# A change to a kernel

A Trainium2 kernel in raw Bass. Each change is traced through the code before it is run; then its result is given, and at the end why.

## The inputs

From the reference program:

~~~python
D_MODEL = 1024
BATCH = 1
SEQ = 128
DEPTH = 2
DEC_BATCH = 1
DEC_SEQ = 512
PAST_LEN = 128
GRID_W = 64
Q_BLOCK = 128
HEAD_DIM = 64
ROPE_BASE = 10000.0
EPS = 1e-6
NEG_INF = -1e30
A_HEADS = 4
A_QK = 32
A_V = 64
B_HEADS = 4
B_KV = 2
WINDOW = 128
C_HEADS = 4
C_KV = 2
D_HEADS = 4
D_Q_LORA = 256
D_KV_LORA = 128
D_NOPE = 64
D_ROPE = 32
D_V = 64
D_QK = D_NOPE + D_ROPE
N_BRANCH = 4
BRANCH_W = 256
PEER_HEADS = 8
PEER_KEYS = 128
PEER_EXPERTS = PEER_KEYS * PEER_KEYS
PEER_QDIM = 256
PEER_HALF = PEER_QDIM // 2
PEER_TOPK = 16
PEER_CHUNK = 128
IN_SIZES = (A_HEADS * 2 * A_QK, A_HEADS * 2 * A_QK, A_HEADS * A_V,
            B_HEADS * HEAD_DIM, B_KV * HEAD_DIM, B_KV * HEAD_DIM,
            C_HEADS * HEAD_DIM, C_KV * HEAD_DIM, C_KV * HEAD_DIM,
            D_Q_LORA, D_KV_LORA, D_ROPE, N_BRANCH * D_MODEL)
IN_COLS = sum(IN_SIZES)
kernel_name = 'hybrid_diffusion_prefix_trunk_step'
~~~

The reference program's inputs, by name, type and shape:

~~~text
x_prompt: float32 [1, 128, 1024]
x_sample: float32 [1, 512, 1024]
c: float32 [1, 1024]
cache_a_k: float32 [1, 2, 128, 4, 2, 32]
cache_a_v: float32 [1, 2, 128, 4, 64]
cache_b_k: float32 [1, 2, 128, 2, 64]
cache_b_v: float32 [1, 2, 128, 2, 64]
cache_c_k: float32 [1, 2, 128, 2, 64]
cache_c_v: float32 [1, 2, 128, 2, 64]
cache_d_ckv: float32 [1, 2, 128, 128]
cache_d_krope: float32 [1, 2, 128, 32]
c_ctx: float32 [1024]
ada_w: float32 [2, 1024, 6144]
ada_b: float32 [2, 6144]
norm1_g: float32 [2, 1024]
norm2_g: float32 [2, 1024]
w_in: float32 [2, 1024, 6304]
a_lam: float32 [2, 4, 32]
a_qk_g: float32 [2, 2, 32]
a_subln_g: float32 [2, 64]
b_sink: float32 [2, 4]
b_qk_g: float32 [2, 2, 64]
c_qk_g: float32 [2, 2, 64]
d_qnorm_g: float32 [2, 256]
d_kvnorm_g: float32 [2, 128]
w_d_qb: float32 [2, 256, 384]
w_d_kvb: float32 [2, 128, 512]
d_qk_g: float32 [2, 2, 96]
w_branch: float32 [2, 4, 256, 1024]
w_out: float32 [2, 1024, 1024]
peer_wq: float32 [2, 1024, 2048]
peer_subkeys: float32 [2, 8, 2, 128, 128]
peer_u: float32 [2, 16384, 1024]
peer_v: float32 [2, 16384, 1024]
~~~

## The kernel

This version passes the check below. Parts that the changes do not touch are left out, as marked.

~~~python
import math
from contextlib import ExitStack
import numpy as np
import concourse.bass as bass
from concourse import mybir
F32 = mybir.dt.float32
F32R = mybir.dt.float32r
U32 = mybir.dt.uint32
ALU = mybir.AluOpType
ACT = mybir.ActivationFunctionType
AX = mybir.AxisListType
P = 128
D = 1024
DC = D // P
DEPTH = 2
LAT, CTX, PAST = 512, 128, 128
TOK = LAT + CTX
KEYS = LAT + PAST + CTX
NEWK = LAT + PAST
TILES = TOK // P
# ... lines 21 to 24 left out
A_QK, HD, D_QK, D_NOPE, D_ROPE = 32, 64, 96, 64, 32
HEADS = 4
SCALE = {"A": A_QK ** -0.5, "B": HD ** -0.5, "C": HD ** -0.5, "D": D_QK ** -0.5}
PH, PK, TOPK = 8, 128, 16
SUB = 2 * PH
E1 = PK
AHEAD, BESIDE = 8, 4
# ... lines 32 to 48 stand in the diff
G_AQ, G_AK, G_BQ, G_BK, G_CQ, G_CK = range(128, 134)
G_QA, G_CKV, G_DQ, G_DK, G_SUB = 134, 136, 137, 138, 139
G_LAM, G_SINK, G_LINIT, G_LREST = 140, 268, 272, 273
G_ALL = 274
# ... lines 53 to 59 left out
        self.tensor, self.at, self.end = tensor, start, size
# ... lines 61 to 70 left out
EARLY = TILES * PER_TILE
LATE = E1 - EARLY
# ... lines 73 to 75 left out
def build(nc, xT, csT, consts, trig, vecs, ada, wfm, wv, wdq, wkv, wgate, wout, wq, subk, uT, vtab,
# ... lines 77 to 93 left out
    NBAR = 9
    with ExitStack() as ctx:
        def sb(name, shape, dt=F32):
            return ctx.enter_context(nc.sbuf_tensor(name, shape, dt))
        def sem(name):
            return ctx.enter_context(nc.semaphore(name))
        XT = sb("XT", [P, DC, TOK])
        HT = sb("HT", [P, DC, TOK])
        HR = sb("HR", [P, 2, DC, TOK], F32R)
        UR = sb("UR", [P, 2, 2, D], F32R)
        WR = sb("WR", [P, RING, SLOT])
        CN = sb("CN", [P, C_ALL])
        GN = sb("GN", [P, G_ALL])
        MD = sb("MD", [P, 96])
        CS = sb("CS", [P, 16])
# ... lines 109 to 114 left out
        HB = sb("HB", [P, 4, 2, TOK], F32R)
        GT = sb("GT", [P, 4, TOK])
        HW = sb("HW", [P, 4, TOK])
        PS = ctx.enter_context(nc.psum_tensor("PS", [P, 8, 512], F32))
        PF = PS[:, :, :].rearrange("p a b -> p (a b)")
        def bank(b, n=512, parts=P):
            return PF[0:parts, 512 * b:512 * b + n]
# ... lines 122 to 125 left out
        band = {"prev": CN[:, C_PREV:C_PREV + P], "next": CN[:, C_NEXT:C_NEXT + P]}
        iota = CN[:, C_IOTA:C_IOTA + P]
# ... lines 128 to 133 stand in the diff
        MX, NM_, SU, RC, ES = (SM[:, 104 + 8 * i:112 + 8 * i] for i in range(5))
        a = Arena(AR, 0, AF)
# ... lines 136 to 162 left out
        NSQ, NSTD, NRS = n_.take(DC, TOK), n_.take(TOK), n_.take(TOK)
# ... lines 164 to 176 left out
        AC = HT
        bar, layer_free = sem("phase_ends"), sem("layer_free")
        c_in, l_in, x_in = sem("consts_in"), sem("layer_in"), sem("x_in")
        w_in = [sem(f"weights_in{k}") for k in range(RING)]
        w_used = sem("weights_used")
        cs_ready, mod_copied, lam_sum, lam_exp = sem("cs_ready"), sem("mod_copied"), sem("lam_sum"), sem("lam_exp")
        cs_sig = sem("cs_sig")
        sq_ready, ss_ready, std_ready = sem("norm_squares"), sem("norm_sums"), sem("norm_std")
        pj_ready, y_ready, qs_ready, qstd_ready = sem("proj_ready"), sem("raw_ready"), sem("head_sums"), sem("head_std")
        yn_ready, rot_ready, t1_ready, rope_done = sem("normed"), sem("rotated"), sem("cos_part"), sem("rope_done")
        v_out = sem("v_out")
        st_out = sem("states_out")
        s_ready, nm_ready, exp_done, p_ready = sem("scores"), sem("neg_max"), sem("exp_done"), sem("probs")
        t_ready, pt_ready, pv_done, o_done = sem("probs_turned"), sem("probs_t_out"), sem("pv_done"), sem("heads_out")
        sub_sq, sub_ss, sub_std = sem("sub_squares"), sem("sub_sums"), sem("sub_std")
        g_ready, sg_ready, gm_free = sem("gate_ready"), sem("sigmoid_ready"), sem("gated")
        wo_done, q_done = sem("residual_added"), sem("peer_q_out")
        sc_ready, s_evac, cm_ready, ce_ready, tk_ready = (sem(n) for n in (
# ... lines 195 to 200 stand in the diff
        u_in = [sem(f"u_in{k}") for k in range(2)]
        v_in, g_in = [sem(f"v_in{k}") for k in range(2)], [sem(f"g_in{k}") for k in range(2)]
        u_used, ge_done, h_ready, o_ready, ac_done = (sem(n) for n in (
            "u_used", "gelu_done", "gated_gelu", "expert_sums", "expert_sums_added"))
        a_out, a_in = ([sem(f"{n}{k}") for k in range(2)] for n in ("activations_stored", "activations_in"))
        y_out = sem("y_out")
# ... lines 207 to 218 left out
        def phase_end(eng, l, n):
            eng.drain().then_inc(bar, 1)
            eng.wait_ge(bar, l * (4 * NBAR) + 4 * (n + 1))
            settled(eng)
# ... lines 223 to 228 left out
        def _(sp):
            sp.dma_start(CN[:, :], consts).then_inc(c_in, 16)
            sp.dma_start(CS[:, :], csT).then_inc(c_in, 16)
            sp.dma_start(XT[:, :, :], xT).then_inc(x_in, 16)
            def load(l, n, dst, src):
                sp.wait_ge(w_used, l * BLOCKS + (n + 1))
                sp.dma_start(dst, src).then_inc(w_in[n % RING], 16)
# ... lines 236 to 256 stand in the diff
                        sp.dma_start(WR[:, k, 0:SLOT], wgate[l, i * RING + k]).then_inc(w_in[k], 16)
                for n in range(N_WOUT):
                    load(l, B_WOUT + n, WR[:, (B_WOUT + n) % RING, 0:D], wout[l, n])
                for n in range(N_WQ):
                    if n == RING:
                        sp.wait_ge(bar, l * (4 * NBAR) + 4 * 6)
                        sp.dma_start(SK[:, :, :], subk[l]).then_inc(l_in, 16)
                    load(l, B_WQ + n, WR[:, (B_WQ + n) % RING, 0:D], wq[l, n])
                def load_u(i, step, n):
                    sp.wait_ge(u_split, l * E1 + i * step + (n + 1))
# ... lines 267 to 278 left out
                def late(i, first, last):
                    for k in range(4):
                        if not last or k < 2:
                            load_u(i, 4, first + EARLY + k + 2)
                        if k == 0:
                            sp.wait_ge(bar, l * (4 * NBAR) + 4 * 8)
                        if k % 2 == 0:
                            sp.wait_ge(o_ready, l * (4 * E1) + i * 16 + (4 * first + 4 * k + 8))
                            sp.dma_start(GT[:, k:k + 2, :], pair(gates, i, k, first + EARLY)).then_inc(g_in[k // 2], 16)
                        load_v(i, first + k, first + EARLY + k)
                with sp.Fori(0, LATE // 4 - 1) as i:
                    late(i, 0, False)
                late(0, LATE - 4, True)
# ... lines 292 to 298 stand in the diff
            sp.wait_ge(layer_free, DEPTH + 1)
            sp.dma_start(yT, XT[:, :, :]).then_inc(y_out, 16)
            sp.wait_ge(y_out, 16)
            sp.wait_ge(st_out, 48 * DEPTH)
        @block.tensor
        def _(pe):
            for _ in range(RING):
                pe.nop().then_inc(w_used, 1)
# ... lines 307 to 322 left out
            def halves(l, n):
                m = SPLIT_NO[n]
                pe.wait_ge(split, l * N_SPLIT + (m + 1))
                return lambda w, c: UR[:, m % 2, w, c * P:(c + 1) * P]
            def of_h(h, c, lo, hi):
# ... lines 328 to 334 stand in the diff
                    pe.wait_ge(sq_ready, l * (2 * DC) + (which * DC + c + 1))
                    last = both(cols(0), ones, lambda lo, hi: NSQ[:, c, lo:hi], c == 0, c == DC - 1)
                last.then_inc(ss_ready, 1)
            def project(l, n):
# ... lines 339 to 342 left out
                if kind == "dq":
# ... lines 344 to 350 left out
                    last.then_inc(w_used if j == HEADS - 1 else pj_ready, 1)
                elif kind == "dk":
                    w = weights(l, B_KV)
                    both(cols(base, D_QK), w[:, j * D_QK:(j + 1) * D_QK], lambda lo, hi: KT[:, 4, lo:hi], True, False, KEYS)
                    both(cols(base, D_QK), sel_kr, lambda lo, hi: KR[0:D_ROPE, lo:hi], False, True, KEYS).then_inc(pj_ready, 1)
# ... lines 356 to 361 stand in the diff
                kind, _ = items[n]
                if n not in norm_no:
# ... lines 364 to 404 left out
            def scores(l, u):
                br, j, t, hh = units[u]
                h = 2 * j + hh
                for g in maps_of[u]:
# ... lines 409 to 416 left out
                    else:
                        rows = slice(64 * (h // 2), 64 * (h // 2) + 64)
                        b = 2 if br == "B" else 4
                        q, k = QT[rows, b + h % 2, qcols(t)], KT[rows, 2 if br == "B" else 3, :]
                    at = 1024 * (g % 2)
                    for lo, hi in key_spans(br, t):
                        last = pe.matmul(PF[:, at:at + hi - lo], q, k[:, lo:hi], start=True, stop=True)
                        at += hi - lo
                    last.then_inc(s_ready, 1)
            def turn(l, u):
                br, j, t, hh = units[u]
                pe.wait_ge(p_ready, l * NU + (u + 1))
                if u >= 1:
                    pe.wait_ge(pt_ready, l * NU + u)
                for i in range(len(key_tiles(br, t))):
                    last = pe.transpose(PF[:, 2048 + P * i:2048 + P * i + P], PB[:, u % 3, 0, P * i:P * i + P], ident)
                last.then_inc(t_ready, 1)
            def weigh(l, u):
                br, j, t, hh = units[u]
# ... lines 436 to 444 left out
                out = PF[64 * hh:64 * hh + 64, 3072 + 512 * (u // 2 % 2):3072 + 512 * (u // 2 % 2) + P]
                for i, kt in enumerate(tiles):
                    last = pe.matmul(out, v(kt), PT[:, u % 2, P * i:P * i + P], start=i == 0, stop=i == len(tiles) - 1)
                last.then_inc(pv_done, 1)
            pe.wait_ge(c_in, 32)
# ... lines 450 to 464 stand in the diff
                    if s == N_FM:
                        values(l)
# ... lines 467 to 474 left out
                d_values(l)
                phase_end(pe, l, 1)
# ... lines 477 to 482 stand in the diff
                        weigh(l, s - 3)
                phase_end(pe, l, 2)
                for j in range(2):
                    pe.wait_ge(sub_sq, l * 2 + (j + 1))
                    both(cols(1024 * j), grp64, lambda lo, hi: HSQ[:, j, lo:hi], True, True).then_inc(sub_ss, 1)
# ... lines 488 to 494 stand in the diff
                            last = split_product(cols(1024 * (k % 2)), lambda w, c: UR[:, (SPLIT_NO[B_GATE] + k) % 2, w, c * P:(c + 1) * P],
                                                 c, c == 0, c == DC - 1, of_h, TWO)
                        last.then_inc(g_ready, 1)
# ... lines 498 to 500 left out
                        last.then_inc(w_used, 1)
                pe.wait_ge(gm_free, l * N_GATE + (N_GATE + 2))
                for n in range(N_WOUT):
# ... lines 504 to 509 left out
                    last.then_inc(w_used, 1)
                phase_end(pe, l, 4)
                norm(l, 1)
                phase_end(pe, l, 5)
                for n in range(N_WQ):
                    part = halves(l, B_WQ + n)
# ... lines 516 to 521 stand in the diff
                pe.wait_ge(l_in, l * 96 + 96)
                for t in range(TILES):
# ... lines 524 to 529 left out
                def u_chunk(i, step, n, c):
                    if c == 0:
                        pe.wait_ge(u_split, l * E1 + i * step + (n + 3))
                        pe.wait_ge(ge_done, l * E1 + i * step + (n + 1))
                    last = split_product(cols(1024 * (n % 2)), lambda w, c: UR[:, n % 2, w, c * P:(c + 1) * P],
                                         c, c == 0, c == DC - 1, of_h, TWO)
# ... lines 536 to 549 stand in the diff
                            pe.wait_ge(hot_ready, l * (32 * TILES) + i * BATCHES + (32 * t + m + 1))
                            pe.wait_ge(g_evac, l * (32 * TILES) + i * BATCHES + (32 * t + m + 1))
                            for k in range(4):
                                last = pe.matmul(bank(5 + b)[:, P * k:P * k + P], HOT[:, b, 2 * k, :], HOT[:, b, 2 * k + 1, :],
# ... lines 554 to 578 left out
        def _(act):
# ... lines 580 to 585 left out
            nc.scalar.activation(SM[:, 144:160], CS[:, :], ACT.Sigmoid).then_inc(cs_sig, 1)
            act.wait_ge(x_in, 16)
            def norm(l, which):
                for c in range(DC):
# ... lines 590 to 595 stand in the diff
                kind, j = items[n]
                base = 1024 * (n % 2)
                if n < N_FM or (kind, j) == ("dq", HEADS - 1):
                    used(l, B_FM + n if n < N_FM else B_DQ)
                else:
                    act.wait_ge(pj_ready, l * (2 * HEADS - 1) + (j + 1 if kind == "dq" else HEADS + j))
                if kind == "kr":
                    nc.scalar.copy(KR[0:D_ROPE, 0:LAT], PF[0:D_ROPE, base:base + LAT])
                    nc.scalar.copy(KR[0:D_ROPE, NEWK:KEYS], PF[0:D_ROPE, base + LAT:base + TOK]).then_inc(y_ready, 1)
# ... lines 605 to 615 left out
            def std(l, n):
# ... lines 617 to 624 left out
                nc.scalar.activation(STD[0:parts, n % 2, 0:w], PF[0:parts, 2048:2048 + w], ACT.Sqrt, bias=eps[0:parts],
                                     scale=1.0 / size).then_inc(qstd_ready, 1)
            def exps(l, u):
# ... lines 628 to 630 left out
                for g in maps_of[u]:
# ... lines 632 to 637 left out
                    nc.scalar.activation(PB[:, u % 3, maps[g][1], 0:n], PF[:, 1024 * (g % 2):1024 * (g % 2) + n], ACT.Exp,
                                         bias=NM_[:, s], scale=SCALE[br], accum_out=SU[:, s]).then_inc(exp_done, 1)
            def turned(l, u):
# ... lines 641 to 645 left out
                nc.scalar.copy(PT[:, u % 2, 0:n], PF[:, 2048:2048 + n]).then_inc(pt_ready, 1)
            def heads(l, g):
                br, j, t, _ = units[2 * g]
                act.wait_ge(pv_done, l * NU + (2 * g + 2))
                nc.scalar.copy(OUT[:, 2 * "ABCD".index(br) + j, qcols(t)], bank(6 + g % 2, P)).then_inc(o_done, 1)
            def sigmoid(l, i, k):
                act.wait_ge(g_ready, l * N_GATE + i * 4 + (k + 1))
                act.wait_ge(gm_free, l * N_GATE + i * 4 + (k + 1))
# ... lines 654 to 660 stand in the diff
                nc.scalar.copy(UR[:, m % 2, 0, :], WR[:, n % RING, 0:D]).then_inc(hi_ready, 1)
            with act.Fori(0, DEPTH) as l:
# ... lines 663 to 671 stand in the diff
                    if s == N_FM:
                        for n in range(2, N_V):
                            high(l, B_V + n)
                        used(l, B_V + N_V - 1)
                        for t in range(TILES):
                            nc.scalar.copy(VT[:, t if t < 4 else 5, :], bank(t if t < 4 else 7)).then_inc(v_out, 1)
# ... lines 678 to 688 left out
                for s in range(NU + 4):
                    if s < NU:
                        exps(l, s)
                    if 2 <= s < NU + 2:
# ... lines 693 to 698 stand in the diff
                for j in range(2):
                    act.wait_ge(sub_ss, l * 2 + (j + 1))
                    nc.scalar.activation(HSTD[:, j, :], PF[:, 1024 * j:1024 * j + TOK], ACT.Sqrt, bias=eps,
                                         scale=1.0 / HD).then_inc(sub_std, 1)
# ... lines 703 to 716 stand in the diff
                        sigmoid(l, i, k)
                for k in range(4):
# ... lines 719 to 729 stand in the diff
                        high(l, B_WQ + n + 2)
                    nc.scalar.copy(PQ[:, n, :], PF[:, 1024 * (n % 4):1024 * (n % 4) + TOK]).then_inc(q_done, 1)
                def high_u(i, step, n):
                    act.wait_ge(u_in[n % 2], l * (8 * E1) + i * (8 * step) + 16 * (n // 2 + 1))
                    act.wait_ge(u_used, l * E1 + i * step + (n + 1))
                    nc.scalar.copy(UR[:, n % 2, 0, :], WR[:, n % 2, 0:D]).then_inc(uh_ready, 1)
                def gelu(dst, i, step, n):
                    act.wait_ge(u_used, l * E1 + i * step + (n + 3))
                    nc.scalar.activation(dst, PF[:, 1024 * (n % 2):1024 * (n % 2) + TOK], ACT.Gelu).then_inc(ge_done, 1)
                def early(i, n):
                    high_u(i, 2, n + 2)
                    act.wait_ge(a_out[n % 2], l * (8 * EARLY) + i * 16 + 16 * (n // 2 + 1))
                    gelu(AS[:, n % 2, :], i, 2, n)
                    act.wait_ge(ge_done, l * E1 + i * 2 + (n + 3))
                    act.dma_start(early_rows[i * 2 + n], AS[:, n % 2, :]).then_inc(a_out[n % 2], 16)
                high_u(0, 0, 0)
                high_u(0, 0, 1)
                for t in range(TILES):
# ... lines 748 to 750 left out
                    nc.scalar.copy(SS[:, t % 2, :], PF[:, 0:2048]).then_inc(s_evac, 1)
# ... lines 752 to 755 left out
                    settled(act)
                phase_end(act, l, 6)
# ... lines 758 to 774 stand in the diff
                        for m in range(BATCHES):
                            act.wait_ge(gmm_done, l * (32 * TILES) + i * BATCHES + (32 * t + m + 3))
                            nc.scalar.copy(GB[:, :, bass.ds(i * HALF + 4 * m, 4)],
                                           bank(5 + m % 2).rearrange("p (t e) -> p e t", t=4)).then_inc(g_evac, 1)
# ... lines 779 to 808 left out
        def _(dve):
# ... lines 810 to 813 left out
            for _ in range(2):
                dve.nop().then_inc(gm_free, 1)
                dve.nop().then_inc(ac_done, 1)
            dve.wait_ge(c_in, 32)
            dve.wait_ge(cs_sig, 1)
            nc.vector.tensor_tensor(CS[:, :], CS[:, :], SM[:, 144:160], ALU.mult).then_inc(cs_ready, 1)
            dve.wait_ge(x_in, 16)
            def norm(l, which):
# ... lines 822 to 840 stand in the diff
                        "ckv": lambda: KT[:, 4, :], "qa": lambda: QA[:, j, :],
                        "dq": lambda: DQ[0:D_QK, j, :], "dk": lambda: DK[0:D_QK, j, :]}[kind]()
            def head_norm(l, n):
# ... lines 844 to 847 left out
                gcol = {"aq": G_AQ, "ak": G_AK, "bq": G_BQ, "bk": G_BK, "cq": G_CQ, "ck": G_CK, "qa": G_QA + 1,
# ... lines 849 to 874 left out
            def maxima(l, u):
                br, j, t, hh = units[u]
                for g in maps_of[u]:
                    s = slice(g % 8, g % 8 + 1)
                    n = P * len(key_tiles(br, t))
                    at = 1024 * (g % 2)
# ... lines 881 to 932 left out
            with dve.Fori(0, DEPTH) as l:
# ... lines 934 to 937 left out
                nc.vector.tensor_tensor(GSUB, GN[:, G_SUB:G_SUB + 1], GN[:, G_LREST:G_LREST + 1], ALU.mult)
                dve.drain()
                nc.vector.reduce_sum(LAMS, lamp, AX.X).then_inc(lam_sum, 1)
                dve.wait_ge(lam_exp, l + 1)
# ... lines 942 to 959 stand in the diff
                        head_norm(l, s - 1)
                    if s >= 2:
                        rope(l, s - 2)
                phase_end(dve, l, 1)
                for s in range(NU + 1):
                    if s < NU:
# ... lines 966 to 971 stand in the diff
                    nc.vector.reciprocal(HRS[:, j, :], HSTD[:, j, :])
                    dve.drain()
                    nc.vector.scalar_tensor_tensor(OUT[:, j, :], OUT[:, j, :], GSUB, HRS[:, j, :], ALU.mult, ALU.mult)
                phase_end(dve, l, 3)
                with dve.Fori(0, DC) as i:
                    for k in range(4):
                        dve.wait_ge(sg_ready, l * N_GATE + i * 4 + (k + 1))
                        dve.wait_ge(w_used, l * BLOCKS + i * 4 + (RING + B_GATE + k + 1))
# ... lines 980 to 982 left out
                        else:
                            nc.vector.tensor_tensor(GM[:, k % 2, :], SG[:, k % 2, :], br, ALU.mult)
                            dve.drain()
                            nc.vector.tensor_tensor(YS[:, i, :], YS[:, i, :], GM[:, k % 2, :], ALU.add).then_inc(gm_free, 1)
                for n in range(N_WOUT):
                    dve.wait_ge(w_used, l * BLOCKS + (RING + B_WOUT + n + 1))
                    for g, (lo, hi) in enumerate(((0, LAT), (LAT, TOK))):
                        last = nc.vector.scalar_tensor_tensor(XT[:, n, lo:hi], PF[:, 1024 * (n % 2) + lo:1024 * (n % 2) + hi],
                                                              MD4[:, 2, n, g:g + 1], XT[:, n, lo:hi], ALU.mult, ALU.add)
                    last.then_inc(wo_done, 1)
# ... lines 993 to 998 stand in the diff
                c1, c2 = (x.rearrange("p (h k) -> p h k", h=PH) for x in (S1, S2))
# ... lines 1000 to 1048 left out
                def gate_and_add(i, m0, activations):
                    for k in range(4):
                        activations(i, k)
                        if k % 2 == 0:
                            dve.wait_ge(g_in[k // 2], l * (4 * E1) + i * 16 + (4 * m0 + 16))
                        nc.vector.tensor_tensor(HW[:, k, :], HW[:, k, :], GT[:, k, :], ALU.mult)
                        dve.drain()
                        if k % 2 == 0:
                            dve.wait_ge(o_ready, l * (4 * E1) + i * 16 + (4 * (m0 + k) + 8))
                        nc.vector.tensor_copy(HB[:, k, 0, :], HW[:, k, :])
                        dve.drain()
                        nc.vector.tensor_tensor(HB[:, k, 1, :], HW[:, k, :], HB[:, k, 0, :].bitcast(F32), ALU.subtract).then_inc(h_ready, 1)
                    for half in range(2):
                        dve.drain()
                        for d in range(DC):
                            dve.wait_ge(o_ready, l * (4 * E1) + i * 16 + (4 * m0 + 16 + 8 * half + d + 1))
                            nc.vector.tensor_tensor(AC[:, d, :], AC[:, d, :], PF[:, 2048 + 1024 * (d % 2):2048 + 1024 * (d % 2) + TOK],
# ... lines 1066 to 1078 stand in the diff
                        nc.vector.scalar_tensor_tensor(XT[:, c, lo:hi], AC[:, c, lo:hi], MD4[:, 5, c, g:g + 1],
                                                       XT[:, c, lo:hi], ALU.mult, ALU.add)
                phase_end(dve, l, 8)
                dve.drain().then_inc(layer_free, 1)
        @block.gpsimd
        def _(pool):
# ... lines 1085 to 1088 left out
            def low(dst, src, high, sem_):
                nc.gpsimd.tensor_tensor(dst, src, high.bitcast(F32), ALU.subtract).then_inc(sem_, 1)
            def low_block(l, n):
                m = SPLIT_NO[n]
# ... lines 1093 to 1099 stand in the diff
                    r = rope_no[n]
                    parts = D_QK if kind in ("dq", "dk") else P
                    tab = {"a": 0, "b": 1, "c": 1, "d": 2}[kind[0]]
                    pool.wait_ge(yn_ready, l * NN + (norm_no[n] + 1))
                    if r >= 2:
# ... lines 1105 to 1112 stand in the diff
                    if s == N_FM:
                        for n in range(2, N_V):
# ... lines 1115 to 1130 stand in the diff
                    low(UR[:, n % 2, 1, :], WR[:, n % 2, 0:D], UR[:, n % 2, 0, :], u_split)
                def low_v(i, m):
                    pool.wait_ge(vh_ready, l * E1 + i * 4 + (m + 1))
                    low(VR[:, m % 4, 1, :], WR[:, 2 + m % 2, 0:D], VR[:, m % 4, 0, :], v_split)
# ... lines 1135 to 1204 left out
def kernel(**inputs):
# ... lines 1206 to 1217 left out
    ada, wfm, wv, wdq, wkv, wgate, wout, wq, vecs, subk = ([] for _ in range(10))
# ... lines 1219 to 1263 left out
    ins = dict(xT=xT, csT=csT, consts=make_consts(), trig=make_trig(), vecs=np.stack(vecs), ada=np.stack(ada),
               wfm=np.stack(wfm), wv=np.stack(wv), wdq=np.stack(wdq), wkv=np.stack(wkv), wgate=np.stack(wgate),
# ... lines 1266 to 1287 left out
~~~

## The check

Each version is built for the chip and then run in the instruction-level simulator with its race detector on. The run must end, and the outputs must be finite and agree with the reference within bounds. A version can fail by a data race, a semaphore race, a deadlock, NaN or inf, wrong values, a read of memory that it has not written, or a refusal by the build. The simulator fills memory that was never written with NaN and refuses most reads of bytes that still belong to an earlier tile.

## Change 1, to the kernel above

~~~diff
--- before.py
+++ after.py
@@ -32,17 +32,22 @@
 PER_TILE = AHEAD + BESIDE
 RING = 4
 SLOT = 1280
-N_ADA, N_FM, N_V, N_GATE, N_WOUT, N_WQ = 48, 14, 4, 32, 8, 16
-B_FM = N_ADA
+N_ADA1, N_ADA2, N_FM, N_V, N_GATE, N_WOUT, N_WQ = 16, 32, 14, 4, 32, 8, 16
+N_ADA = N_ADA1 + N_ADA2
+B_FM = N_ADA1
 B_V = B_FM + N_FM
 B_DQ = B_V + N_V
 B_KV = B_DQ + 1
-B_GATE = B_KV + 1
+B_ADA2 = B_KV + 1
+B_GATE = B_ADA2 + N_ADA2
 B_WOUT = B_GATE + N_GATE
 B_WQ = B_WOUT + N_WOUT
 BLOCKS = B_WQ + N_WQ
-assert BLOCKS % RING == 0 and B_GATE % RING == 0
-PER_SLOT = BLOCKS // RING
+assert BLOCKS % RING == 0 and B_GATE % RING == 0 and B_ADA2 % RING == 0
+def loads(n):
+    pairs = sum(m % RING == n % RING for m in [*range(N_ADA1), *range(B_ADA2, B_GATE)] if m < n)
+    return n // RING - (pairs if n % 2 else 0)
+PER_SLOT = [loads(BLOCKS + k) for k in range(RING)]
 SPLIT_NO = {n: i for i, n in enumerate([*range(B_FM, B_DQ), *range(B_GATE, B_WOUT), *range(B_WQ, BLOCKS)])}
 N_SPLIT = len(SPLIT_NO)
 G_ADAB, G_N1, G_N2 = 0, 96, 112
@@ -128,6 +133,7 @@
         sel_kr = CN[0:D_ROPE, C_SEL:C_SEL + D_QK]
         iota16 = CN[:, C_I16:C_I16 + 16]
         eps = CN[:, C_EPS:C_EPS + 1]
+        MOD2 = PF[:, 2560 + 256:2560 + 264]
         MD4 = MD[:, :].rearrange("p (w c g) -> p w c g", w=6, c=DC)
         SC = SM[:, 0:32].rearrange("p (n c g) -> p n c g", n=2, c=DC)
         LAMP, LAMS, LAME, NLAM, GSUB = SM[:, 32:96], SM[:, 96:98], SM[:, 98:100], SM[:, 100:101], SM[:, 101:102]
@@ -195,6 +201,7 @@
             "sub_scores", "sub_scores_out", "chosen_minus_max", "chosen_exp", "choice_ready"))
         tr_ready, ewt_ready, hot_ready, gmm_done, g_evac, gd_out = (sem(n) for n in (
             "choice_turned", "choice_t_out", "one_hots", "gates_spread", "gates_copied", "gates_stored"))
+        ht_ready, hs_ready, hh_ready, hr_ready = sem("h_scaled"), sem("h_shifted"), sem("h_high"), sem("h_parts")
         hi_ready, split = sem("high_parts"), sem("blocks_split")
         ss_out, ss_in = [sem(f"sub_scores_stored{k}") for k in range(2)], sem("sub_scores_in")
         uh_ready, vh_ready, u_split, v_split = (sem(n) for n in ("u_high", "v_high", "u_split", "v_split"))
@@ -236,21 +243,29 @@
             with sp.Fori(0, DEPTH) as l:
                 sp.wait_ge(layer_free, l + 1)
                 sp.dma_start(GN[:, :], vecs[l]).then_inc(l_in, 16)
-                with sp.Fori(0, N_ADA // RING) as i:
-                    for k in range(RING):
-                        sp.wait_ge(w_used, l * BLOCKS + i * RING + (k + 1))
-                        sp.dma_start(WR[:, k, 0:D], ada[l, i * RING + k]).then_inc(w_in[k], 16)
-                sp.wait_ge(bar, l * (4 * NBAR) + 4)
+                def load_ada(i, k, first, at):
+                    sp.wait_ge(w_used, l * BLOCKS + i * RING + (at + k + 2))
+                    sp.dma_start(WR[:, k:k + 2, 0:D], ada[l, bass.ds(i * RING + (first + k), 2)].rearrange("a b t -> b a t")
+                                 ).then_inc(w_in[k], 16)
+                with sp.Fori(0, N_ADA1 // RING) as i:
+                    for k in (0, 2):
+                        load_ada(i, k, 0, 0)
+                for n in range(RING):
+                    load(l, B_FM + n, WR[:, (B_FM + n) % RING, 0:D], wfm[l, n])
+                sp.wait_ge(hr_ready, l * (2 * DC) + DC)
                 sp.dma_start(TG[:, :, :], trig).then_inc(l_in, 16)
                 sp.dma_start(KT[:, :, LAT:NEWK], cache_k[l]).then_inc(l_in, 16)
                 sp.dma_start(KR[0:D_ROPE, LAT:NEWK], cache_kr[l]).then_inc(l_in, 16)
                 sp.dma_start(VT[:, 4, :], cache_v[l]).then_inc(l_in, 16)
-                for n in range(N_FM):
+                for n in range(RING, N_FM):
                     load(l, B_FM + n, WR[:, (B_FM + n) % RING, 0:D], wfm[l, n])
                 for n in range(N_V):
                     load(l, B_V + n, WR[:, (B_V + n) % RING, 0:D], wv[l, n])
                 load(l, B_DQ, WR[:, B_DQ % RING, 0:2 * HEADS * D_QK], wdq[l])
                 load(l, B_KV, WR[:, B_KV % RING, 0:HEADS * (D_QK + HD)], wkv[l])
+                with sp.Fori(0, N_ADA2 // RING) as i:
+                    for k in (0, 2):
+                        load_ada(i, k, N_ADA1, B_ADA2)
                 with sp.Fori(0, N_GATE // RING) as i:
                     for k in range(RING):
                         sp.wait_ge(w_used, l * BLOCKS + i * RING + (B_GATE + k + 1))
@@ -292,7 +307,7 @@
                 with sp.Fori(0, EARLY // 4) as i:
                     for k in range(4):
                         if k % 2 == 0:
-                            sp.wait_ge(o_ready, l * (4 * E1) + i * 16 + (4 * LATE + 4 * k + 8))
+                            sp.wait_ge(h_ready, l * E1 + i * 4 + (LATE + k + 2))
                             sp.dma_start(GT[:, k:k + 2, :], pair(gates, i, k, 0)).then_inc(g_in[k // 2], 16)
                             sp.dma_start(HW[:, k:k + 2, :], pair(early_rows, i, k, 0)).then_inc(a_in[k // 2], 16)
                         load_v(i, LATE + k, k)
@@ -328,7 +343,7 @@
                 return HR[:, h, c, lo:hi]
             TWO = ((0, 512), (512, TOK))
             def weights(l, n):
-                pe.wait_ge(w_in[n % RING], l * (16 * PER_SLOT) + 16 * (n // RING + 1))
+                pe.wait_ge(w_in[n % RING], l * (16 * PER_SLOT[n % RING]) + 16 * (loads(n) + 1))
                 return WR[:, n % RING, :]
             def norm(l, which):
                 for c in range(DC):
@@ -356,6 +371,8 @@
                 else:
                     part = halves(l, B_FM + n)
                     for c in range(DC):
+                        if n == 0:
+                            pe.wait_ge(hr_ready, l * (2 * DC) + (c + 1))
                         last = split_product(cols(base), part, c, c == 0, c == DC - 1, of_h, TWO)
                     last.then_inc(w_used, 1)
             def head_sums(l, n):
@@ -450,15 +467,18 @@
             pe.wait_ge(cs_ready, 1)
             with pe.Fori(0, DEPTH) as l:
                 norm(l, 0)
-                with pe.Fori(0, N_ADA // RING) as i:
+                def modulation(i, k, at, out):
+                    if k % 2 == 0:
+                        pe.wait_ge(w_in[k], l * (16 * PER_SLOT[k]) + i * 16 + 16 * (at // RING + 1))
+                    if k == 0:
+                        pe.wait_ge(mod_copied, l * (N_ADA // RING) + i + (1 if at == 0 else N_ADA1 // RING + 1))
+                    for c in range(DC):
+                        last = pe.matmul(out[:, 2 * k:2 * k + 2], WR[:, k, c * P:(c + 1) * P], CS[:, 2 * c:2 * c + 2],
+                                         start=c == 0, stop=c == DC - 1)
+                    last.then_inc(w_used, 1)
+                with pe.Fori(0, N_ADA1 // RING) as i:
                     for k in range(RING):
-                        pe.wait_ge(w_in[k], l * (16 * PER_SLOT) + i * 16 + 16)
-                        if k == 0:
-                            pe.wait_ge(mod_copied, l * (N_ADA // RING) + i + 1)
-                        for c in range(DC):
-                            last = pe.matmul(bank(7, 8)[:, 2 * k:2 * k + 2], WR[:, k, c * P:(c + 1) * P], CS[:, 2 * c:2 * c + 2],
-                                             start=c == 0, stop=c == DC - 1)
-                        last.then_inc(w_used, 1)
+                        modulation(i, k, 0, bank(7, 8))
                 phase_end(pe, l, 0)
                 pe.wait_ge(l_in, l * 96 + 80)
                 for s in range(NI + 2):
@@ -477,6 +497,8 @@
                 for s in range(NU + 3):
                     if s < NU:
                         scores(l, s)
+                    if s % 2 == 0 and 0 <= (s - 4) // 2 < N_ADA2:
+                        modulation((s - 4) // 2 // RING, (s - 4) // 2 % RING, B_ADA2, MOD2)
                     if 2 <= s < NU + 2:
                         turn(l, s - 2)
                     if s >= 3:
@@ -488,7 +510,7 @@
                 phase_end(pe, l, 3)
                 with pe.Fori(0, DC) as i:
                     for k in range(4):
-                        pe.wait_ge(w_in[k], l * (16 * PER_SLOT) + i * 16 + 16 * (B_GATE // RING + 1))
+                        pe.wait_ge(w_in[k], l * (16 * PER_SLOT[k]) + i * 16 + 16 * (loads(B_GATE + k) + 1))
                         pe.wait_ge(gm_free, l * N_GATE + i * 4 + (k + 1))
                         pe.wait_ge(split, l * N_SPLIT + i * 4 + (SPLIT_NO[B_GATE] + k + 1))
                         for c in range(DC):
@@ -516,6 +538,8 @@
                     if n >= 4:
                         pe.wait_ge(q_done, l * N_WQ + (n - 3))
                     for c in range(DC):
+                        if n == 0:
+                            pe.wait_ge(hr_ready, l * (2 * DC) + (DC + c + 1))
                         last = split_product(cols(1024 * (n % 4)), part, c, c == 0, c == DC - 1, of_h, TWO)
                     last.then_inc(w_used, 1)
                 pe.wait_ge(q_done, l * N_WQ + N_WQ)
@@ -536,14 +560,18 @@
                     if c == DC - 1:
                         last.then_inc(u_used, 1)
                 for t in range(TILES):
-                    with pe.Fori(0, AHEAD // 2) as i:
+                    with pe.Fori(0, AHEAD // 2 - 1) as i:
                         for k in range(2):
                             for c in range(DC):
                                 u_chunk(i, 2, PER_TILE * t + k, c)
+                    for c in range(DC):
+                        u_chunk(0, 0, PER_TILE * t + AHEAD - 2, c)
                     pe.wait_ge(tk_ready, l * TILES + (t + 1))
                     for i in range(3):
                         last = pe.transpose(PF[:, 2048 + P * i:2048 + P * i + P], EW[:, i, :], ident)
                     last.then_inc(tr_ready, 1)
+                    for c in range(DC):
+                        u_chunk(0, 0, PER_TILE * t + AHEAD - 1, c)
                     with pe.Fori(0, 2) as i:
                         for m in range(BATCHES):
                             b = m % 2
@@ -590,6 +618,17 @@
                     nc.scalar.activation(NSQ[:, c, :], XT[:, c, :], ACT.Square).then_inc(sq_ready, 1)
                 act.wait_ge(ss_ready, l * 2 + (which + 1))
                 nc.scalar.activation(NSTD, PF[:, 0:TOK], ACT.Sqrt, bias=eps, scale=1.0 / D).then_inc(std_ready, 1)
+            def high_h(l, which):
+                for c in range(DC + 1):
+                    if c < DC:
+                        act.wait_ge(ht_ready, l * (2 * DC) + (which * DC + c + 1))
+                        for g, span in enumerate((slice(0, LAT), slice(LAT, TOK))):
+                            last = nc.scalar.activation(HT[:, c, span], HT[:, c, span], ACT.Identity, bias=MD4[:, 3 * which, c, g:g + 1],
+                                                        scale=1.0)
+                        last.then_inc(hs_ready, 1)
+                    if c >= 1:
+                        act.wait_ge(hs_ready, l * (2 * DC) + (which * DC + c))
+                        nc.scalar.copy(HR[:, 0, c - 1, :], HT[:, c - 1, :]).then_inc(hh_ready, 1)
             def used(l, n):
                 act.wait_ge(w_used, l * BLOCKS + (RING + n + 1))
             def raw(l, n):
@@ -654,7 +693,7 @@
                 nc.scalar.activation(SG[:, k % 2, :], PF[:, 1024 * (k % 2):1024 * (k % 2) + TOK], ACT.Sigmoid).then_inc(sg_ready, 1)
             def high(l, n):
                 m = SPLIT_NO[n]
-                act.wait_ge(w_in[n % RING], l * (16 * PER_SLOT) + 16 * (n // RING + 1))
+                act.wait_ge(w_in[n % RING], l * (16 * PER_SLOT[n % RING]) + 16 * (loads(n) + 1))
                 before = [x for x in SPLIT_NO if SPLIT_NO[x] == m - 2]
                 if before:
                     used(l, before[0])
@@ -663,9 +702,10 @@
                 norm(l, 0)
                 act.wait_ge(lam_sum, l + 1)
                 nc.scalar.activation(LAME, LAMS, ACT.Exp).then_inc(lam_exp, 1)
-                phase_end(act, l, 0)
                 high(l, B_FM)
                 high(l, B_FM + 1)
+                phase_end(act, l, 0)
+                high_h(l, 0)
                 for s in range(NI + 1):
                     if s < N_FM:
                         high(l, B_FM + s + 2)
@@ -693,6 +733,14 @@
                         turned(l, s - 2)
                     if s >= 4 and (s - 4) % 2 == 1:
                         heads(l, (s - 4) // 2)
+                def high_gate(i, k):
+                    m = SPLIT_NO[B_GATE] + k
+                    act.wait_ge(w_in[k % 4], l * (16 * PER_SLOT[k % 4]) + i * 16 + 16 * (loads(B_GATE + k) + 1))
+                    if k >= 2:
+                        act.wait_ge(g_ready, l * N_GATE + i * 4 + (k - 1))
+                    nc.scalar.copy(UR[:, m % 2, 0, :], WR[:, k % 4, 0:D]).then_inc(hi_ready, 1)
+                for k in range(2):
+                    high_gate(0, k)
                 phase_end(act, l, 2)
                 for j in range(2):
                     nc.scalar.activation(HSQ[:, j, :], OUT[:, j, :], ACT.Square).then_inc(sub_sq, 1)
@@ -703,14 +751,6 @@
                 act.wait_ge(st_out, l * 48 + 48)
                 settled(act)
                 phase_end(act, l, 3)
-                def high_gate(i, k):
-                    m = SPLIT_NO[B_GATE] + k
-                    act.wait_ge(w_in[k % 4], l * (16 * PER_SLOT) + i * 16 + 16 * (B_GATE // RING + k // 4 + 1))
-                    if k >= 2:
-                        act.wait_ge(g_ready, l * N_GATE + i * 4 + (k - 1))
-                    nc.scalar.copy(UR[:, m % 2, 0, :], WR[:, k % 4, 0:D]).then_inc(hi_ready, 1)
-                for k in range(2):
-                    high_gate(0, k)
                 with act.Fori(0, DC - 1) as i:
                     for k in range(4):
                         high_gate(i, k + 2)
@@ -719,11 +759,12 @@
                     if k < 2:
                         high_gate(DC - 1, k + 2)
                     sigmoid(l, DC - 1, k)
+                for n in range(2):
+                    high(l, B_WQ + n)
                 phase_end(act, l, 4)
                 norm(l, 1)
                 phase_end(act, l, 5)
-                for n in range(2):
-                    high(l, B_WQ + n)
+                high_h(l, 1)
                 for n in range(N_WQ):
                     used(l, B_WQ + n)
                     if n + 2 < N_WQ:
@@ -758,17 +799,18 @@
                 act.dma_start(S1, sub_rows[0]).then_inc(ss_in, 16)
                 for t in range(TILES):
                     n0 = PER_TILE * t
-                    with act.Fori(0, AHEAD // 2 - 1) as i:
+                    with act.Fori(0, AHEAD // 2 - 2) as i:
                         for k in range(2):
                             early(i, n0 + k)
                     act.wait_ge(cm_ready, l * TILES + (t + 1))
                     nc.scalar.activation(CE, CM, ACT.Exp).then_inc(ce_ready, 1)
-                    for k in range(AHEAD - 2, AHEAD):
+                    for k in range(AHEAD - 4, AHEAD - 1):
                         early(0, n0 + k)
                     act.wait_ge(tr_ready, l * TILES + (t + 1))
                     nc.scalar.copy(EWT.rearrange("p a b -> p (a b)"), PF[:, 2048:2048 + 3 * P]).then_inc(ewt_ready, 1)
                     if t + 1 < TILES:
                         act.dma_start(S1, sub_rows[t + 1]).then_inc(ss_in, 16)
+                    early(0, n0 + AHEAD - 1)
                     if t >= 1:
                         act.wait_ge(gd_out, l * (16 * TILES) + 16 * t)
                     with act.Fori(0, 2) as i:
@@ -822,19 +864,12 @@
                 dve.wait_ge(std_ready, l * 2 + (which + 1))
                 nc.vector.reciprocal(NRS, NSTD)
                 dve.drain()
-                for c in range(DC):
-                    nc.vector.tensor_tensor(HT[:, c, :], XT[:, c, :], NRS, ALU.mult)
-                dve.drain()
+            def scaled(l, which):
                 for c in range(DC):
                     for g, span in enumerate((slice(0, LAT), slice(LAT, TOK))):
-                        nc.vector.tensor_scalar(HT[:, c, span], HT[:, c, span], SC[:, which, c, g:g + 1],
-                                                MD4[:, 3 * which, c, g:g + 1], ALU.mult, ALU.add)
-                dve.drain()
-                for c in range(DC):
-                    nc.vector.tensor_copy(HR[:, 0, c, :], HT[:, c, :])
-                dve.drain()
-                for c in range(DC):
-                    nc.vector.tensor_tensor(HR[:, 1, c, :], HT[:, c, :], HR[:, 0, c, :].bitcast(F32), ALU.subtract)
+                        last = nc.vector.scalar_tensor_tensor(HT[:, c, span], XT[:, c, span], SC[:, which, c, g:g + 1], NRS[:, span],
+                                                              ALU.mult, ALU.mult)
+                    last.then_inc(ht_ready, 1)
             def target(kind, j):
                 return {"aq": lambda: QT[:, j, :], "bq": lambda: QT[:, 2 + j, :], "cq": lambda: QT[:, 4 + j, :],
                         "ak": lambda: KT[:, j, :], "bk": lambda: KT[:, 2, :], "ck": lambda: KT[:, 3, :],
@@ -942,18 +977,20 @@
                 nc.vector.tensor_tensor(NLAM, LAME[:, 1:2], LAME[:, 0:1], ALU.subtract)
                 dve.drain()
                 nc.vector.tensor_tensor(NLAM, NLAM, GN[:, G_LINIT:G_LINIT + 1], ALU.subtract)
-                with dve.Fori(0, N_ADA // RING) as i:
+                with dve.Fori(0, N_ADA1 // RING) as i:
                     dve.wait_ge(w_used, l * BLOCKS + i * RING + 2 * RING)
                     nc.vector.tensor_copy(MD[:, bass.ds(i * 8, 8)], bank(7, 8)).then_inc(mod_copied, 1)
-                dve.drain()
-                nc.vector.tensor_tensor(MD[:, :], MD[:, :], GN[:, G_ADAB:G_ADAB + 96], ALU.add)
-                dve.drain()
-                for which, gcol in enumerate((G_N1, G_N2)):
+                def finish_modulation(lo, hi, which, gcol):
+                    dve.drain()
+                    nc.vector.tensor_tensor(MD[:, lo:hi], MD[:, lo:hi], GN[:, G_ADAB + lo:G_ADAB + hi], ALU.add)
+                    dve.drain()
                     gain = GN[:, gcol:gcol + 16].rearrange("p (c g) -> p c g", c=DC)
                     nc.vector.scalar_tensor_tensor(SC[:, which], MD4[:, 3 * which + 1], 1.0, gain, ALU.add, ALU.mult)
+                finish_modulation(0, 2 * N_ADA1, 0, G_N1)
                 dve.drain()
                 norm(l, 0)
                 phase_end(dve, l, 0)
+                scaled(l, 0)
                 dve.wait_ge(l_in, l * 96 + 80)
                 for s in range(1, NI + 2):
                     if s <= NI:
@@ -966,6 +1003,12 @@
                         maxima(l, s)
                     if s >= 1:
                         normalise(l, s - 1)
+                    if s >= 12 and (s - 12) % 8 == 0 and (s - 12) // 8 < N_ADA2 // RING:
+                        g = (s - 12) // 8
+                        dve.wait_ge(w_used, l * BLOCKS + (RING + B_ADA2 + RING * (g + 1)))
+                        at = 2 * (N_ADA1 + RING * g)
+                        nc.vector.tensor_copy(MD[:, at:at + 8], MOD2).then_inc(mod_copied, 1)
+                finish_modulation(2 * N_ADA1, 2 * N_ADA, 1, G_N2)
                 phase_end(dve, l, 2)
                 for j in range(2):
                     dve.wait_ge(sub_std, l * 2 + (j + 1))
@@ -993,6 +1036,7 @@
                 phase_end(dve, l, 4)
                 norm(l, 1)
                 phase_end(dve, l, 5)
+                scaled(l, 1)
                 phase_end(dve, l, 6)
                 I1U, CIU, CAU, CBU = (x.bitcast(U32) for x in (I1, CI, CA, CB))
                 s1, s2 = (x.rearrange("p (b k) -> p b k", b=SUB) for x in (S1, S2))
@@ -1066,13 +1110,36 @@
                                                     ALU.add).then_inc(ac_done, 1)
                 def gelu_done(i, k):
                     dve.wait_ge(ge_done, l * E1 + i * 4 + (EARLY + k + 3))
-                def loaded(i, k):
-                    if k % 2 == 0:
-                        dve.wait_ge(a_in[k // 2], l * (4 * EARLY) + i * 16 + 16)
+                def gate_step(i, k, step):
+                    if step == 0:
+                        dve.wait_ge(a_in[k // 2 % 2], l * (4 * EARLY) + i * 16 + (16 * (k // 4) + 16))
+                        dve.wait_ge(g_in[k // 2 % 2], l * (4 * E1) + i * 16 + (4 * LATE + 16 * (k // 4) + 16))
+                    e = k % 4 + step // 3
+                    if step % 3 == 0:
+                        nc.vector.tensor_tensor(HW[:, e, :], HW[:, e, :], GT[:, e, :], ALU.mult)
+                        return
+                    dve.drain()
+                    if step % 3 == 1:
+                        nc.vector.tensor_copy(HB[:, e, 0, :], HW[:, e, :])
+                    else:
+                        nc.vector.tensor_tensor(HB[:, e, 1, :], HW[:, e, :], HB[:, e, 0, :].bitcast(F32), ALU.subtract).then_inc(h_ready, 1)
+                def add_sums(i, k, gate_next):
+                    dve.drain()
+                    for d in range(DC):
+                        dve.wait_ge(o_ready, l * (4 * E1) + i * 16 + (4 * LATE + 16 + 4 * k + d + 1))
+                        nc.vector.tensor_tensor(AC[:, d, :], AC[:, d, :], PF[:, 2048 + 1024 * (d % 2):2048 + 1024 * (d % 2) + TOK],
+                                                ALU.add).then_inc(ac_done, 1)
+                        if gate_next and d >= 2:
+                            gate_step(i, k + 2, d - 2)
                 with dve.Fori(0, LATE // 4) as i:
                     gate_and_add(i, 0, gelu_done)
-                with dve.Fori(0, EARLY // 4) as i:
-                    gate_and_add(i, LATE, loaded)
+                for step in range(6):
+                    gate_step(0, 0, step)
+                with dve.Fori(0, EARLY // 4 - 1) as i:
+                    add_sums(i, 0, True)
+                    add_sums(i, 2, True)
+                add_sums(EARLY // 4 - 1, 0, True)
+                add_sums(EARLY // 4 - 1, 2, False)
                 dve.drain()
                 for c in range(DC):
                     for g, (lo, hi) in enumerate(((0, LAT), (LAT, TOK))):
@@ -1093,7 +1160,14 @@
                 pool.wait_ge(hi_ready, l * N_SPLIT + (m + 1))
                 low(UR[:, m % 2, 1, :], WR[:, n % RING, 0:D], UR[:, m % 2, 0, :], split)
             with pool.Fori(0, DEPTH) as l:
+                def low_h(which):
+                    for c in range(DC):
+                        pool.wait_ge(hh_ready, l * (2 * DC) + (which * DC + c + 1))
+                        low(HR[:, 1, c, :], HT[:, c, :], HR[:, 0, c, :], hr_ready)
+                low_block(l, B_FM)
+                low_block(l, B_FM + 1)
                 phase_end(pool, l, 0)
+                low_h(0)
                 pool.wait_ge(l_in, l * 96 + 80)
                 def cos_part(n):
                     kind, _ = items[n]
@@ -1105,8 +1179,6 @@
                         pool.wait_ge(rope_done, l * NR + (r - 1))
                     nc.gpsimd.tensor_tensor(T1[0:parts, r % 2, :], YN[0:parts, r % 2, :], TG[0:parts, 2 * tab, :],
                                             ALU.mult).then_inc(t1_ready, 1)
-                low_block(l, B_FM)
-                low_block(l, B_FM + 1)
                 for s in range(NI + 2):
                     if s < N_FM:
                         low_block(l, B_FM + s + 2)
@@ -1115,16 +1187,26 @@
                             low_block(l, B_V + n)
                     if s - 2 in rope_no:
                         cos_part(s - 2)
-                for n in range(1, 4):
-                    phase_end(pool, l, n)
-                with pool.Fori(0, DC) as i:
+                phase_end(pool, l, 1)
+                def low_gate(i, k):
+                    m = SPLIT_NO[B_GATE] + k
+                    pool.wait_ge(hi_ready, l * N_SPLIT + i * 4 + (m + 1))
+                    low(UR[:, m % 2, 1, :], WR[:, k % 4, 0:D], UR[:, m % 2, 0, :], split)
+                for k in range(2):
+                    low_gate(0, k)
+                phase_end(pool, l, 2)
+                phase_end(pool, l, 3)
+                with pool.Fori(0, DC - 1) as i:
                     for k in range(4):
-                        m = SPLIT_NO[B_GATE] + k
-                        pool.wait_ge(hi_ready, l * N_SPLIT + i * 4 + (m + 1))
-                        low(UR[:, m % 2, 1, :], WR[:, k, 0:D], UR[:, m % 2, 0, :], split)
+                        low_gate(i, k + 2)
+                for k in range(2):
+                    low_gate(DC - 1, k + 2)
+                for n in range(2):
+                    low_block(l, B_WQ + n)
                 phase_end(pool, l, 4)
                 phase_end(pool, l, 5)
-                for n in range(N_WQ):
+                low_h(1)
+                for n in range(2, N_WQ):
                     low_block(l, B_WQ + n)
                 def low_u(i, step, n):
                     pool.wait_ge(uh_ready, l * E1 + i * step + (n + 1))
~~~

### Trace

1. Hunks in order.
- Constants: ada blocks split 16 + 32; `loads`, `PER_SLOT` recount `w_in`.
- `MOD2 = PF[:, 2816:2824]`; new semaphores `ht_ready`, `hs_ready`, `hh_ready`, `hr_ready`.
- SP: paired ada loads, four FM loads early, TG/cache loads behind `hr_ready`, ada2 loads before the gate loads.
- SP early experts: GT/HW loads wait on `h_ready`.
- PE: `weights` recount, `hr_ready` waits, `modulation` twice, the second inside attention, gate wait, one `u_chunk` moved after the transposes.
- ACT: `high_h`, `high` and `high_gate` moved before phase ends, early chunks rearranged.
- DVE: `scaled`, `finish_modulation`, MOD2 copies in attention, `gate_step`/`add_sums`.
- Pool: `low_h`, `low_block` and `low_gate` moved.

2. Block numbers: B_FM=16, B_V=30, B_DQ=34, B_KV=35, B_ADA2=36, B_GATE=68, B_WOUT=100, B_WQ=108, BLOCKS=124. All asserted multiples of 4 hold. Slots 0 and 2 get 31 loads a layer; slots 1 and 3 lose 12 paired ones, so 19. `loads(16)`=4 and `loads(17)`=0; `loads(68)`=17 and `loads(69)`=17-12=5, which is exactly blocks 17, 21, 25, 29, 33. The counts agree.

3. Can `load_ada` overwrite a slot in use? For the pair k, k+1 it waits `w_used` at n+2 with n the first block. With four initial increments, that means block n-3, the last user of the higher slot, is done. PE waits on `w_in[k]` only for even k, and its odd k follows in the same queue; one DMA carries both blocks. The ada2 wait is `16*(36//4+1)`=160 at i=0, matching nine earlier loads plus one. Safe.

4. `mod_copied`: ada1 waits i+1, ada2 waits i+5, 12 per layer. Four ada1 copies and eight ada2 copies make 12, on a base of 1 that the old wait already implies. The DVE wait `RING + B_ADA2 + RING*(g+1)` names the whole group. MD columns 0..31 are w=0,1; columns 32..95 are filled before phase 2 ends, and MD4 w=2 is first read in the output projection. The drains around both `finish_modulation` calls order SC.

5. Does early splitting deadlock phase 0? ACT `high(l, B_FM)` needs FM loads, SP needs `w_used`, PE gives it from ada1, and PE needs `w_in` from the ada1 loads, `sq_ready` from ACT's squares, issued before `high`, and DVE copies. `high_h` and `low_h` run on `ht_ready`, `hs_ready`, `hh_ready`; none waits on `l_in`. SP then sees `hr_ready` at l*16+8 and loads TG and the three caches, which releases the `l_in` waits at 80. No cycle.

6. Operands of the new path: `scalar_tensor_tensor` takes XT and NRS in SBUF with a [P,1] scalar; ACT Identity takes a [P,1] bias; Pool `low` touches HT and HR in SBUF only. HT is shifted after `ht_ready`, copied after `hs_ready`, and read by Pool after `hh_ready`. Each semaphore has one incrementing engine. PE waits chunk by chunk for `hr_ready`. Legal and ordered.

7. `scaled(l, 1)` reads NRS after phase end 5, while SP loads SK once `bar` shows `4 * 6`, the same phase end. Do SK and NRS share arena bytes? The allocation lines are left out; no verdict rests on this.

8. Gate prefetch: `high_gate(0, 0)` waits `w_in[0]` at 16*18 and writes UR slot 18%2=0, whose last reader was a V block finished before phase 1 ended. Pool's eight groups are 2 + 28 + 2 = 32 blocks. The counts hold.

9. MOD2 in attention. `turn` writes `PF[:, 2048 + P*i : ...]` for each key tile. The widest unit has five key tiles, so columns 2048..2687: bank 4 and the first quarter of bank 5. ACT reads the same span in `nc.scalar.copy(PT[:, u % 2, 0:n], PF[:, 2048:2048 + n])`. MOD2 starts at 2816: no bytes overlap, but it is column 256 of bank 5 (2560..3071). The page on PSUM states that two engines in one bank and quadrant collide even at disjoint columns.

10. Is the PE write ordered after ACT's read? Step s of PE is `scores(s)`, `modulation`, `turn(s-2)`, `weigh(s-3)`. Take s=6. Step 5 issued `turn(3)` and `weigh(2)`. ACT's `turned(3)` may now be reading banks 4 and 5. The wait that covers it, `pe.wait_ge(pt_ready, l * NU + u)` with u=4, stands in `turn(4)`, after the modulation. `modulation` itself waits only `w_in` (even k) and `mod_copied` (k=0). `weigh(2)` concerns the PT of unit 2.

11. Could `scores(6)` close it? Part of its waits is left out. Reuse of its double score buffer requires at most the exponentials of unit 5. ACT in step 5 issues `exps(l, 5)` before `turned(l, 3)`, so that requirement says nothing of the copy. The printed lines thus leave an unordered PE write and ACT read of bank 5.

12. The DVE side: at s=12 it copies MOD2 after `normalise(11)` and a `w_used` wait for PE step 10's modulation. `normalise(11)` needs `exps(11)`, which ACT issues before `turned(9)`. PE's `turn(9)` at step 11 precedes the `mod_copied` wait of step 12. Hence, where the unit so turned has five key tiles (unit 9 has one, in bank 4), DVE reads bank 5 with its `turn` writing it or its `turned` reading it, nothing ordering them. This second pair depends on no modulation timing. The pattern arises at s=20, 44, 60 and 68, where the unit has five tiles. The start flags only clear bits; the transposes do not accumulate, so values are not the issue.

13. PEER tile loop: PE runs chunks 0..5, 6, transposes, 7. ACT runs early 0..3, CE, 4..6, EWT, 7. Chunk 7 needs gelu 5 and the split of block 7, made in early 5. No cycle.

14. Early experts: `gate_step(i, 2, ...)` writes HB[2..3] after `o_ready` passed 4*LATE+16+16i+3, beyond the previous pair's end; the k=4 case writes HB[0..1] after the first half's eight sums. HB reuse is covered. SP's `h_ready` wait, 70 at i=0, k=0, needs a starting value of 4; those initial increments are in left-out lines, as are PE's waits on `h_ready`.

15. Weighing: counts, phase ends and the new norm pipeline hold in the printed lines. Unresolved are the SK bytes and the base of `h_ready`. The fault that the code shows, and that comes first in the layer, is MOD2 sharing bank 5 with the turned probabilities without an order between PE, ACT and DVE. The forecast is a PSUM bank conflict in attention, reported as a data race; what tempers it is that the bytes are disjoint.

Verdict before the run: it fails with a data race (chance of passing: 42 in 100).

### Result

The version failed with a data race.

~~~text
PsumBankConflict: PSUM bank conflict (core 0): PE WRITE(PS) and the earlier Activation READ(PS) both use PSUM bank 5, partitions 0-31, and nothing orders them: the earlier instruction is Activation instruction #138 and engine PE is only synchronized with Activation instructions through #137.
Prior Instruction I-9258 : ACT TensorCopy wait:S[probs_turned]>=R[Activation_tmp_9255] out=[dt.float32@AR_set+24448:[[25300, 128], [1, 640]]] in=[dt.float32@PS_set+2048:[[4096, 128], [1, 640]]]  update:S[probs_t_out]++1
Current Instruction I-2309 :  PE Matmult wait:S[mod_copied]>=R[PE_tmp_2306] out=[dt.float32@PS_set+2816:[[4096, 128], [1, 2]]] in=[dt.float32@CS_set:[[16, 128], [1, 2]], dt.float32@WR_set:[[5120, 128], [1, 128]]] start_tensor_calc=True stop_tensor_calc=False tile_size=(128, 128) tile_position=(0, 0) 
~~~

## Trying a fix

Steps 9 to 12 found it: Activation #138 reads 640 columns from 2048, into bank 5; PE writes MOD2 at 2816, synchronized only through #137. The repair must order both pairs: `modulation` after `pt_ready`, and the DVE copy of MOD2 before the same step's `turn`.

~~~diff
--- before.py
+++ after.py
@@ -499,5 +499,8 @@
                         scores(l, s)
                     if s % 2 == 0 and 0 <= (s - 4) // 2 < N_ADA2:
+                        pe.wait_ge(pt_ready, l * NU + (s - 2))
                         modulation((s - 4) // 2 // RING, (s - 4) // 2 % RING, B_ADA2, MOD2)
+                        if (s - 4) // 2 % RING == RING - 1:
+                            pe.wait_ge(mod_copied, l * (N_ADA // RING) + (N_ADA1 // RING + 2 + (s - 4) // 2 // RING))
                     if 2 <= s < NU + 2:
                         turn(l, s - 2)
@@ -1004,6 +1007,6 @@
                     if s >= 1:
                         normalise(l, s - 1)
-                    if s >= 12 and (s - 12) % 8 == 0 and (s - 12) // 8 < N_ADA2 // RING:
-                        g = (s - 12) // 8
+                    if s >= 10 and (s - 10) % 8 == 0 and (s - 10) // 8 < N_ADA2 // RING:
+                        g = (s - 10) // 8
                         dve.wait_ge(w_used, l * BLOCKS + (RING + B_ADA2 + RING * (g + 1)))
                         at = 2 * (N_ADA1 + RING * g)
~~~

At step 10, PE issues `scores(10)`, waits for copy 7, finishes the group and waits for DVE. DVE needs only `scores(10)` and the exponentials of unit 9 before it copies, so no cycle appears; `turn(8)` and its ACT read follow. The `mod_copied` count equals that of the next group's first wait. Still open are left-out waits, the base of `h_ready` and the bytes of SK against NRS, any of which could show a second fault. Chance of passing: 66 in 100.

The patched version passed the check.

The run confirms an order among PE, ACT and DVE on bank 5 in the simulator; the patched version was not run on a chip. It cures the fault, giving up overlap: modulation waits for ACT's copy, and every eighth step `turn` waits for DVE. "DVE needs only `scores(10)` and the exponentials of unit 9" omits `w_used`, which PE gives after modulation. No run tested the DVE half alone.

## Why change 1 failed

The PSUM page's rule goes by bank and quadrant, so disjoint columns do not help. Before the change, all modulation blocks ran in bank 7 ahead of `phase_end(pe, l, 0)`, outside attention. A chip could be harmed when the accesses overlap in time: the page measures a TensorE write against a ScalarE read as `PSUM_COLLISION`, status 1004, with wrong data read. This kernel's case is not run there.

The trace in hindsight. Step 10 decided it, on the bank rule quoted in step 9. Its example s = 6 is a k = 1 block, while the message names a k = 0 block; the ordering gap is the same. Step 12 is false in one half. At s = 12 DVE runs `maxima(l, 12)` before the copy, and that needs `scores(12)`, which PE issues after `turn(9)`; so `turn(9)` has finished before DVE reads `MOD2`. The other half does not hold at s = 12 either, since unit 9 has one key tile and `turned(9)` reads bank 4 only, but it stands at s = 20: ACT's `turned(17)` may still read bank 5 beside DVE's `tensor_copy`. The patched version removes that second hazard too: it copies at s = 18, after a modulation block that waited for `turned(15)`, and holds `turn(16)` until `mod_copied` counts the copy. Steps 7, 11 and 14 leaned on left-out lines. The doubts over SK against NRS and over the base of `h_ready` lie in code that the patch leaves alone, so the passing run settles them for the simulator only.

To carry over. When a change parks a new result in the spare columns of a PSUM bank, list every engine that touches that bank in the same partition quadrants, even at disjoint columns. Check that each new write and read is ordered after the other engines' earlier accesses, and that their next accesses are ordered after it, directly or through a chain of waits.
